# A change to a kernel

A Trainium2 kernel in Tile. Each change is traced through the code before it is run; then its result is given, and at the end why.

## The reference

~~~python
import jax, jax.numpy as jnp
from jax import lax
import numpy as np
D_MODEL = 1024
BATCH = 1
SEQ = 1024
DEPTH = 2
SB_HEADS = 8
SB_HEAD_DIM = 64
SB_WIDTH = SB_HEADS * SB_HEAD_DIM
MLA_HEADS = 8
MLA_NOPE_DIM = 64
MLA_ROPE_DIM = 32
MLA_V_DIM = 64
MLA_QK_DIM = MLA_NOPE_DIM + MLA_ROPE_DIM
MLA_Q_RANK = 384
MLA_KV_RANK = 256
MLA_WIDTH = MLA_HEADS * MLA_V_DIM
D_FF = 4 * D_MODEL
BLOCK_Q = 128
ROPE_THETA = 10000.0
NORM_EPS = 1e-6
N_MOD = 6
IN_WIDTHS = (SB_WIDTH, SB_WIDTH, SB_WIDTH, MLA_Q_RANK, MLA_KV_RANK, MLA_ROPE_DIM, D_MODEL, D_MODEL)
IN_DIM = sum(IN_WIDTHS)
kernel_name = "hybrid_stickbreaking_mla_sqrelu_adaln"
def _rms_norm(x, g):
    xf = x.astype(jnp.float32)
    y = xf * lax.rsqrt(jnp.mean(xf * xf, axis=-1, keepdims=True) + NORM_EPS)
    return y.astype(x.dtype) * g
def _split_cols(p, widths):
    outs, start = [], 0
    for w in widths:
        outs.append(p[..., start:start + w])
        start += w
    return outs
def _rope_tables(positions):
    inv_freq = 1.0 / (ROPE_THETA ** (jnp.arange(0, MLA_ROPE_DIM, 2, dtype=jnp.float32) / MLA_ROPE_DIM))
    ang = positions.astype(jnp.float32)[..., None] * inv_freq
    return jnp.cos(ang), jnp.sin(ang)
def _apply_rope(t, cos, sin):
    half = t.shape[-1] // 2
    t1, t2 = t[..., :half], t[..., half:]
    cs = cos[:, :, None, :].astype(t.dtype)
    sn = sin[:, :, None, :].astype(t.dtype)
    return jnp.concatenate([t1 * cs - t2 * sn, t2 * cs + t1 * sn], axis=-1)
def _stick_breaking_weights(z, mask):
    log_fail = jnp.where(mask, jax.nn.log_sigmoid(-z), 0.0)
    later = lax.cumsum(log_fail, axis=3, reverse=True) - log_fail
    return jnp.where(mask, jnp.exp(jax.nn.log_sigmoid(z) + later), 0.0)
def _softmax_weights(z, mask):
    return jax.nn.softmax(jnp.where(mask, z, -jnp.inf), axis=-1)
def _causal_block_attention(q, k, v, weight_fn, strict):
    seq = q.shape[1]
    scale = q.shape[-1] ** -0.5
    outs = []
    for t0 in range(0, seq, BLOCK_Q):
        end = t0 + BLOCK_Q
        z = jnp.einsum('bqhd,bkhd->bhqk', q[:, t0:end].astype(jnp.float32),
                       k[:, :end].astype(jnp.float32)) * scale
        t_idx = t0 + jnp.arange(BLOCK_Q)[:, None]
        s_idx = jnp.arange(end)[None, :]
        mask = (s_idx < t_idx) if strict else (s_idx <= t_idx)
        w = weight_fn(z, mask)
        outs.append(jnp.einsum('bhqk,bkhd->bqhd', w.astype(v.dtype), v[:, :end]))
    return jnp.concatenate(outs, axis=1)
def setup_inputs(seed: int = 0) -> dict:
    key = jax.random.key(seed)
    ks = jax.random.split(key, 20)
    def nrm(k, shape, fan_in):
        return jax.random.normal(k, shape, jnp.float32) * (fan_in ** -0.5)
    def gain(k, shape):
        return 1.0 + 0.05 * jax.random.normal(k, shape, jnp.float32)
    x = jax.random.normal(ks[0], (BATCH, SEQ, D_MODEL), jnp.float32)
    c = jax.random.normal(ks[1], (BATCH, D_MODEL), jnp.float32)
    offsets = jax.random.randint(ks[2], (BATCH, 1), 0, 1024, dtype=jnp.int32)
    positions = (offsets + jnp.arange(SEQ, dtype=jnp.int32)[None, :]).astype(jnp.int32)
    return {
        "x": x,
        "c": c,
        "positions": positions,
        "w_ada": nrm(ks[3], (DEPTH, D_MODEL, N_MOD * D_MODEL), D_MODEL),
        "b_ada": 0.02 * jax.random.normal(ks[4], (DEPTH, N_MOD * D_MODEL), jnp.float32),
        "g_mix_norm": gain(ks[5], (DEPTH, D_MODEL)),
        "w_in": nrm(ks[6], (DEPTH, D_MODEL, IN_DIM), D_MODEL),
        "g_q_lat": gain(ks[7], (DEPTH, MLA_Q_RANK)),
        "w_q_up": nrm(ks[8], (DEPTH, MLA_Q_RANK, MLA_HEADS * MLA_QK_DIM), MLA_Q_RANK),
        "g_kv_lat": gain(ks[9], (DEPTH, MLA_KV_RANK)),
        "w_kv_up": nrm(ks[10], (DEPTH, MLA_KV_RANK, MLA_HEADS * (MLA_NOPE_DIM + MLA_V_DIM)), MLA_KV_RANK),
        "w_sb_out": nrm(ks[11], (DEPTH, SB_WIDTH, D_MODEL), SB_WIDTH),
        "w_mla_out": nrm(ks[12], (DEPTH, MLA_WIDTH, D_MODEL), MLA_WIDTH),
        "w_mix_out": nrm(ks[13], (DEPTH, D_MODEL, D_MODEL), D_MODEL),
        "g_mlp_norm": gain(ks[14], (DEPTH, D_MODEL)),
        "w_up": nrm(ks[15], (DEPTH, D_MODEL, D_FF), D_MODEL),
        "w_down": nrm(ks[16], (DEPTH, D_FF, D_MODEL), D_FF),
        "g_final": gain(ks[17], (D_MODEL,)),
    }
def reference(x, c, positions, w_ada, b_ada, g_mix_norm, w_in, g_q_lat, w_q_up,
              g_kv_lat, w_kv_up, w_sb_out, w_mla_out, w_mix_out, g_mlp_norm,
              w_up, w_down, g_final):
    B, S, _ = x.shape
    cos, sin = _rope_tables(positions)
    c_act = jax.nn.silu(c)
    for l in range(DEPTH):
        mod = (c_act @ w_ada[l] + b_ada[l])[:, None, :]
        shift1, scale1, gate1, shift2, scale2, gate2 = jnp.split(mod, N_MOD, axis=-1)
        h = _rms_norm(x, g_mix_norm[l]) * (1.0 + scale1) + shift1
        p = h @ w_in[l]
        q_sb, k_sb, v_sb, q_lat, kv_lat, k_rope, gate_sb, gate_mla = _split_cols(p, IN_WIDTHS)
        o_sb = _causal_block_attention(
            q_sb.reshape(B, S, SB_HEADS, SB_HEAD_DIM),
            k_sb.reshape(B, S, SB_HEADS, SB_HEAD_DIM),
            v_sb.reshape(B, S, SB_HEADS, SB_HEAD_DIM),
            _stick_breaking_weights, strict=True)
        o_sb = o_sb.reshape(B, S, SB_WIDTH) @ w_sb_out[l]
        q = (_rms_norm(q_lat, g_q_lat[l]) @ w_q_up[l]).reshape(B, S, MLA_HEADS, MLA_QK_DIM)
        kv = (_rms_norm(kv_lat, g_kv_lat[l]) @ w_kv_up[l]).reshape(
            B, S, MLA_HEADS, MLA_NOPE_DIM + MLA_V_DIM)
        k_nope, v_mla = kv[..., :MLA_NOPE_DIM], kv[..., MLA_NOPE_DIM:]
        q_full = jnp.concatenate(
            [q[..., :MLA_NOPE_DIM], _apply_rope(q[..., MLA_NOPE_DIM:], cos, sin)], axis=-1)
        k_pe = _apply_rope(k_rope[:, :, None, :], cos, sin)
        k_full = jnp.concatenate(
            [k_nope, jnp.broadcast_to(k_pe, (B, S, MLA_HEADS, MLA_ROPE_DIM))], axis=-1)
        o_mla = _causal_block_attention(q_full, k_full, v_mla, _softmax_weights, strict=False)
        o_mla = o_mla.reshape(B, S, MLA_WIDTH) @ w_mla_out[l]
        merged = jax.nn.sigmoid(gate_sb) * o_sb + jax.nn.sigmoid(gate_mla) * o_mla
        x = x + gate1 * (merged @ w_mix_out[l])
        h = _rms_norm(x, g_mlp_norm[l]) * (1.0 + scale2) + shift2
        x = x + gate2 * (jnp.square(jax.nn.relu(h @ w_up[l])) @ w_down[l])
    return _rms_norm(x, g_final)
_drawn_inputs = setup_inputs
def setup_inputs(seed=0):
    import zlib
    import numpy as np
    out = dict(_drawn_inputs(seed))
    spreads = {}
    factors = {'g_q_lat': 8.0, 'g_kv_lat': 5.706}
    for name, (base, spread) in spreads.items():
        noise = np.random.default_rng([zlib.crc32(name.encode()), seed]).standard_normal(out[name].shape)
        drawn = base * np.exp(spread * noise) if base else spread * noise
        out[name] = __import__('jax').numpy.asarray(drawn.astype(out[name].dtype))
    for name, factor in factors.items():
        out[name] = (out[name] * factor).astype(out[name].dtype)
    return out
~~~

## The kernel

This version passes the check below. Parts that the changes do not touch are left out, as marked.

~~~python
import heapq
from contextlib import ExitStack
import numpy as np
import concourse.bass as bass
import concourse.tile as tile
from concourse import mybir
from concourse._compat import with_exitstack
F32 = mybir.dt.float32
F32R = mybir.dt.float32r
BF16 = mybir.dt.bfloat16
I32 = mybir.dt.int32
AF = mybir.ActivationFunctionType
# ... lines 13 to 16 left out
P = 128
S = 1024
D = 1024
KT = D // P
HALF = 512
DEPTH = 2
H = 8
HD = 64
QK_DIM = 96
QR = 384
KVR = 256
DFF = 4096
EPS = 1e-6
NEG = -1e30
# ... lines 31 to 43 stand in the diff
def cols(view):
    return view.rearrange("(k p) c -> p k c", p=P)
class View:
    def __init__(self, tile, chain=(), dims=None, box=None):
        self.tile, self.chain = tile, chain
        if box is None:
            dims = [(i, 0, n) for i, n in enumerate(tile.shape)]
            box = [(0, n) for n in tile.shape]
        self.dims, self.box = dims, box
    @property
    def shape(self):
        assert self.dims is not None
        return [b - a for _, a, b in self.dims]
    def __getitem__(self, key):
        chain = self.chain + (("__getitem__", (key,), {}),)
        if self.dims is None:
            return View(self.tile, chain, None, self.box)
        key = key if isinstance(key, tuple) else (key,)
        dims, box = [], list(self.box)
        for i, (d, a, b) in enumerate(self.dims):
# ... lines 64 to 67 left out
            if k.step is None or k.step > 0:
                lo, hi, step = k.indices(b - a)
                box[d] = (a + lo, a + hi)
                if step == 1:
                    dims.append((d, a + lo, a + hi))
                    continue
            return View(self.tile, chain, None, box)
        return View(self.tile, chain, dims, box)
    def _then(self, name, *a, keep=False, **k):
        return View(self.tile, self.chain + ((name, a, k),), self.dims if keep else None, self.box)
    def rearrange(self, *a, **k):
        return self._then("rearrange", *a, **k)
    def broadcast_to(self, *a):
        return self._then("broadcast_to", *a)
    def bitcast(self, dt):
        return self._then("bitcast", dt, keep=True)
    def resolve(self):
        ap = self.tile.get()
        for name, a, k in self.chain:
# ... lines 87 to 90 left out
        self.cls, self.shape, self.dtype, self.name = cls, list(shape), dtype, name
# ... lines 92 to 99 left out
    def rearrange(self, *a, **k):
        return View(self).rearrange(*a, **k)
# ... lines 102 to 105 left out
class Cls:
    def __init__(self, plan, name, slots, make):
        self.plan, self.name, self.slots, self.make = plan, name, list(slots), make
        self.tiles, self.next = [], 0
        for s in self.slots:
            plan.slot_users.setdefault(s, []).append(self)
class Op:
    __slots__ = ("i", "eng", "dur", "fn", "preds", "succs", "n", "ready", "start", "end", "dl", "news", "tiles", "func", "early")
# ... lines 114 to 130 left out
class Plan:
# ... lines 132 to 138 left out
    def tile(self, cls, shape, dtype, name):
        t = PTile(cls, shape, dtype, name)
        self.tiles.append(t)
        return t
    def record(self, engine, method, a, k):
# ... lines 144 to 146 left out
        for i, x in enumerate(a):
            if isinstance(x, View):
                (outs if i == 0 and "out" not in k else ins).append(x)
        for n, x in k.items():
            if isinstance(x, View):
                (outs if n in ("out", "accum_out") else ins).append(x)
        op = Op()
        op.i = len(self.ops)
        op.eng = ENG[engine]
# ... lines 156 to 241 left out
    def schedule(self):
# ... lines 243 to 296 left out
        while done < n:
# ... lines 298 to 307 left out
            for e in engines:
                while free[e] <= now + 1e-6:
                    fu, av = future[e], avail[e]
                    while fu and fu[0][0] <= now + 1e-6:
                        _, i = heapq.heappop(fu)
# ... lines 313 to 417 left out
class Trunk:
    def __init__(self, ctx, tc, I, out):
        self.I, self.out = I, out
# ... lines 421 to 432 left out
        slots = [f"s{i}" for i in range(46)]
        self.hs, self.ws, self.V = slots[:16], slots[16:22], slots[22:]
        self.T = self.cls("T", [f"t{i}" for i in range(6)])
# ... lines 436 to 450 left out
    def cls(self, name, slots):
        return Cls(self.plan, name, slots, self.make_sb)
    def weight_slots(self, *more):
        self.W = {"raw": self.cls("raw", self.ws[:2]), "parts": self.cls("parts", self.ws[2:] + [*more])}
    def vcls(self, name, *idx):
        return self.cls(name, [self.V[i] for i in idx])
    def tile(self, cls, shape, dtype=F32):
        self.uid += 1
        return self.plan.tile(cls, list(shape), dtype, f"{cls.name}_{self.uid}")
    def const(self, shape, dtype=F32):
        return self.tile(self.const_cls, shape, dtype)
    def full(self, cls, dtype=F32):
        return self.tile(cls, [P, S], dtype)
# ... lines 464 to 467 left out
    def dt(self, shape):
        return self.tile(self.dram_cls, shape)
# ... lines 470 to 488 left out
    def small_vectors(self):
        nc, I = self.nc, self.I
# ... lines 491 to 497 left out
        nc.scalar.copy(out=c, in_=ps)
# ... lines 499 to 503 left out
    def layer_vectors(self, l, bank):
        nc, I = self.nc, self.I
# ... lines 506 to 521 left out
    def rope_tables(self, tmp):
        nc, I = self.nc, self.I
# ... lines 524 to 527 left out
        for sl in HALVES:
# ... lines 529 to 564 left out
    def mod_finish(self, l, m, i=0, n=8):
        if m in (1, 4):
            dst = self.mod[l][:, m * 8 + i : m * 8 + i + n]
# ... lines 568 to 571 left out
    def modulation(self, l, parts):
        nc, I = self.nc, self.I
        if l not in self.mod:
            self.mod[l] = self.const([P, 48])
        def finish(m, c0, acc):
            hi, lo = (self.tile(self.A, [P, 256], F32R) for _ in range(2))
            nc.scalar.copy(out=hi, in_=acc)
            nc.gpsimd.tensor_sub(lo, acc, bc(hi))
            yield
            ps = self.bank("tp")
            for j in range(2):
                for i, t in enumerate((hi, lo)):
                    nc.tensor.matmul(
                        ps[:, 2 * j : 2 * j + 2], t[:, j * P : (j + 1) * P], self.ones[:, :2], start=i == 0, stop=i == 1
                    )
                    yield
            self.mod_sums(l, m * 8 + c0 // P, ps, 2)
            if c0 + 256 == D:
                self.mod_finish(l, m)
        before = iter(())
# ... lines 592 to 605 left out
        for _ in before:
# ... lines 607 to 610 left out
    def start(self, jobs):
        nc, I = self.nc, self.I
# ... lines 613 to 643 left out
        def modulate(k, src, sl):
            f = self.tmp()
            hi, lo = self.hh[k][:, sl], self.hl[k][:, sl]
# ... lines 647 to 650 left out
            nc.gpsimd.tensor_sub(lo, f, bc(hi))
        xin, scaled = load(0)
        a, b = HALVES
        turn(scaled, "pp", lambda k, ps: nc.scalar.copy(out=xT[k][:, b], in_=ps))
        turn(xin, "xps", lambda k, ps: nc.scalar.copy(out=xT[k][:, a], in_=ps))
        for c in range(2):
            for m in (1, 0):
                acc = self.tmp()
                for r in range(0, KT, 2):
                    w = self.tile(ac, [P, 2, HALF])
                    c0 = m * D + c * HALF
                    nc.sync.dma_start(out=w, in_=cols(I["w_ada"][0, r * P : (r + 2) * P, c0 : c0 + HALF]))
# ... lines 663 to 665 left out
                for j in range(4):
                    nc.tensor.matmul(
                        ps[:, 2 * j : 2 * j + 1], acc[:, j * P : (j + 1) * P], bc(self.ones[:, :1]), start=True, stop=True
# ... lines 669 to 671 left out
            if c == 0:
                ws = [job[0]() for job in jobs]
                banks = [self.bank("pp") for job in jobs]
            for k in range(4 * c, 4 * c + 4):
                modulate(k, xT[k][:, b], a)
                for ps, w in zip(banks, ws):
                    self.mm3_k(ps, w, self.hh, self.hl, a, k, KT)
# ... lines 679 to 681 left out
        turn(xin, "xps", lambda k, ps: nc.scalar.copy(out=xT[k][:, b], in_=ps))
        self.layer_vectors(1, "xps")
        self.psum("tp", "tp0", "tp1")
        return xT, ws, banks
# ... lines 686 to 693 left out
    def square_sum(self, acc, src, first, eng=None):
        nc = self.nc
        if first:
            nc.scalar.activation(out=acc, in_=src, func=AF.Square)
        else:
            sq = self.tmp()
            nc.scalar.activation(out=sq, in_=src, func=AF.Square)
            (eng or nc.vector).tensor_add(acc, acc, sq)
    def rstd(self, acc, width, tmp):
        nc = self.nc
        hi, lo = tmp(F32R), tmp(F32R)
        nc.scalar.copy(out=hi, in_=acc)
        nc.vector.tensor_sub(lo, acc, bc(hi))
        ps = self.bank("tp")
        nc.tensor.matmul(ps, self.ones, hi, start=True, stop=False)
        nc.tensor.matmul(ps, self.ones, lo, start=False, stop=True)
# ... lines 710 to 722 left out
    def new_h(self):
        self.H = self.cls("H", self.hs)
        h = [[self.tile(self.H, [P, 2, HALF], F32R) for k in range(KT)] for _ in HALVES]
        self.hh, self.hl = ([Part([h[hf][k][:, i] for hf in range(2)]) for k in range(KT)] for i in range(2))
    def norm_half(self, acc, xT, l, o, sl):
        R = self.rstd(acc, D, self.tmp)
        for k in range(KT):
            self.norm_tile(k, R, xT, l, o, sl)
    def norm_tile(self, k, R, xT, l, o, sl):
# ... lines 732 to 738 left out
        hi = self.hh[k][:, sl]
        nc.scalar.activation(out=hi, in_=t, func=AF.Identity, bias=shift)
        nc.vector.scalar_tensor_tensor(
            out=self.hl[k][:, sl], in0=t, scalar=shift, in1=bc(hi), op0=ALU.add, op1=ALU.subtract
        )
    def norm_blocks(self, acc, xT, l, o, hf, cf, cb):
        nc = self.nc
        R = self.rstd(acc, D, self.tmp)
        mod, sl = self.mod[l], HALVES[hf]
        fs, hs = [], []
        for b in range(4):
            f = self.tile(cf, [P, 2, HALF])
            for i in range(2):
                k = 2 * b + i
                shift, gs = mod[:, o + k : o + k + 1], mod[:, o + 8 + k : o + 9 + k]
                t = self.tmp()
                nc.vector.scalar_tensor_tensor(
                    out=t, in0=xT[k][:, sl], scalar=gs, in1=R, op0=ALU.mult, op1=ALU.mult
                )
                nc.scalar.activation(out=f[:, i], in_=t, func=AF.Identity, bias=shift)
# ... lines 759 to 768 stand in the diff
        for view, c0, c1 in pieces:
            self.nc.sync.dma_start(out=raw[:, :, c0:c1], in_=view)
        return self.split_w(raw, kt, width)
    def split_w(self, raw, kt, width=P):
        nc = self.nc
        hi, lo = (self.tile(self.W["parts"], [P, kt, width], F32R) for _ in range(2))
        nc.scalar.copy(out=hi, in_=raw)
        nc.gpsimd.tensor_sub(lo, raw, bc(hi))
        return hi, lo
# ... lines 778 to 781 left out
        mm(ps, a, xl[k][:, sl], start=False, stop=False)
        mm(ps, b, xh[k][:, sl], start=False, stop=k == kt - 1)
    def mm3(self, ps, w, xh, xl, sl, kt):
        for k in range(kt):
            self.mm3_k(ps, w, xh, xl, sl, k, kt)
    def product(self, a, b):
        ps = self.bank("pp")
# ... lines 789 to 834 stand in the diff
                for load, evac, m in jobs:
                    w = load()
                    ps = self.bank("pp")
                    self.mm3(ps[:m], w, xh, xl, sl, kt)
                    evac(ps, sl)
                    yield
        else:
            for load, evac, m in jobs:
                w = load()
                for sl in HALVES:
                    ps = self.bank("pp")
                    self.mm3(ps[:m], w, xh, xl, sl, kt)
                    evac(ps, sl)
                    yield
    def make_v(self, vd):
        nc = self.nc
        vT = self.full(self.c_vT)
        nc.sync.dma_start(out=vT, in_=vd)
        V = []
        for g in range(2):
# ... lines 855 to 863 left out
            hi, lo = v[:, :, 0:4:3, :], v[:, :, 1:3, :]
            nc.scalar.copy(out=hi, in_=ps)
            nc.vector.tensor_sub(lo, ps, bc(hi))
            V.append(v)
        return V
    def scores(self, j, passes, mask):
        nc = self.nc
        ps = self.bank("sc", (P, S))
        n = (j + 1) * P
        qs = slice(j * P, (j + 1) * P)
        for c0 in range(0, n, HALF):
            c1 = min(max(n, c0 + 256), c0 + HALF)
            for i, (q, k) in enumerate(passes):
# ... lines 877 to 882 left out
    def transposes(self, W, j, WT):
        nc = self.nc
        qo = (j % 2) * P
        for g in range(0, j + 1, 4):
# ... lines 887 to 894 left out
            nc.scalar.copy(out=hi, in_=ps[:, :c])
            nc.vector.tensor_sub(wl[:, :c, qo : qo + P], ps[:, :c], bc(hi))
    def new_wt(self, Q):
        WT = []
        for g in range((2 * Q + 2 + 3) // 4):
            WT.append([self.tile(c, [P, 4, 256], F32R) for c in (self.c_wth, self.c_wtl)])
        last = 2 * Q + 1
        for t in WT[last // 4]:
            self.nc.gpsimd.memset(bc(t[:, last % 4, 0:P]), 0.0)
        return WT
    def av(self, V, e, Q, WT, od):
# ... lines 906 to 908 left out
        for t in range(2):
            for kb in range(nk):
                nc.tensor.matmul(
                    acc, V[kb // 4][:, kb % 4, 2 * e : 2 * e + 2, :].rearrange("p a b -> p (a b)"),
# ... lines 913 to 918 left out
        nc.scalar.copy(out=o[mine], in_=acc[other])
        nc.vector.tensor_add(o[mine], acc[mine], o[mine])
        nc.sync.dma_start(out=od[mine, Q * 256 : (Q + 1) * 256], in_=o[mine])
    def sb_weights(self, ps, j):
        nc = self.nc
        n = (j + 1) * P
        F, W = self.full(self.c_F), self.full(self.c_W)
        nc.scalar.activation(out=F[:, :n], in_=ps[:, :n], func=AF.Sigmoid, scale=-0.125)
        nc.scalar.activation(out=W[:, :n], in_=ps[:, :n], func=AF.Sigmoid, scale=0.125)
# ... lines 928 to 931 left out
    def mla_weights(self, ps, j):
# ... lines 933 to 935 left out
        W = self.full(self.c_W)
# ... lines 937 to 943 left out
        if j in ON_ACT:
            nc.scalar.activation(out=W[:, :n], in_=W[:, :n], func=AF.Copy, scale=st[:, 3:4])
# ... lines 946 to 948 left out
    def attend(self, heads, v, weights, mask, od):
# ... lines 950 to 952 left out
        V = None
        LAG = 2
        for i in range(len(units) + LAG + 1):
# ... lines 956 to 961 left out
            if i == 0:
                V = v()
            if LAG <= i < len(units) + LAG:
# ... lines 965 to 967 left out
                self.transposes(Ws.pop(i - LAG), j, WTs[(h, j // 2)])
            if i >= LAG + 1:
                h, j = units[i - LAG - 1]
                if j % 2 == 1:
                    self.av(V, h, j // 2, WTs.pop((h, j // 2)), od)
            yield
    def keep(self, dst, func=AF.Copy):
        def evac(ps, sl):
            g = self.tmp()
            self.nc.scalar.activation(out=g, in_=ps, func=func)
            self.nc.sync.dma_start(out=dst[:, sl], in_=g)
        return evac
    def keep_split(self, d, tmp=None):
        def evac(ps, sl):
            hi, lo = (tmp or self.tmp)(F32R), (tmp or self.tmp)(F32R)
            self.nc.scalar.copy(out=hi, in_=ps)
            self.nc.vector.tensor_sub(lo, ps, bc(hi))
            self.nc.sync.dma_start(out=d[0, :, sl], in_=bc(hi))
            self.nc.sync.dma_start(out=d[1, :, sl], in_=bc(lo))
        return evac
    def two(self):
        return self.dt([2, P, S])
    def layer(self, l, xT, ssq, before):
        nc, I = self.nc, self.I
        win = lambda c0, n=P: cols(I["w_in"][l, :, c0 : c0 + n])
        win_w = lambda c0: lambda: self.load_w([(win(c0), 0, P)], KT)
        self.new_h()
        hh, hl = self.hh, self.hl
        qd, kd, vd, md, gd, od = {}, {}, {}, {}, {}, {}
        def qkv(p):
            qd[p], kd[p], vd[p] = self.two(), self.two(), self.dt([P, S])
            return [
                (win_w(p * P), self.keep_split(qd[p]), P),
                (win_w(512 + p * P), self.keep_split(kd[p]), P),
                (win_w(1024 + p * P), self.keep(vd[p]), P),
# ... lines 1003 to 1009 stand in the diff
        ltmp = lambda dtype=F32: self.tile(c_lt, [P, HALF], dtype)
        def lat_evac(m):
            b, first = (0, m == 0) if m < 3 else (1, m == 3)
            def evac(ps, sl):
                t = raw[m][:, sl]
                nc.scalar.copy(out=t, in_=ps)
                i = b, sl.start // HALF
                if first:
                    acc[i] = ltmp()
                    nc.scalar.activation(out=acc[i], in_=t, func=AF.Square)
                else:
                    sq = ltmp()
                    nc.scalar.activation(out=sq, in_=t, func=AF.Square)
                    nc.vector.tensor_add(acc[i], acc[i], sq)
            return evac
        def rope(ps, sl, n, out):
# ... lines 1026 to 1030 left out
            hi, lo = ltmp(F32R), ltmp(F32R)
            nc.scalar.copy(out=hi, in_=a)
            nc.vector.tensor_sub(lo, a, bc(hi))
            for i, t in enumerate((hi, lo)):
                for r in (0, 64) if n < 64 else (0,):
                    m = n if n < 64 else P
                    o = r // 64 * n
                    nc.sync.dma_start(out=out[i, o : o + m, sl], in_=bc(t[r : r + m]))
        kr = 2176
        def kr_w():
            raw = self.tile(self.W["raw"], [P, KT, P])
# ... lines 1042 to 1044 left out
            return self.split_w(raw, KT)
        def lat_norm(b, tiles, width, g):
            for hf, sl in enumerate(HALVES):
                R = self.rstd(acc[b, hf], width, ltmp)
                for i in tiles:
# ... lines 1050 to 1053 left out
                    nc.scalar.copy(out=lath[i][:, sl], in_=t)
                    nc.vector.tensor_sub(latl[i][:, sl], t, bc(lath[i][:, sl]))
        jobs = [(win_w(1536 + m * P), lat_evac(m), P) for m in range(5)]
        if l == 0:
            xT, ws, banks = self.start(jobs[:4])
        else:
            self.norm_half(ssq[0], xT, l, 0, HALVES[0])
            for _ in before:
                pass
            self.norm_half(ssq[1], xT, l, 0, HALVES[1])
        c_raw, c_lh, c_cs = self.vcls("lraw", *range(18, 23)), self.vcls("lh", *range(8, 13)), self.vcls("cs", 13, 14)
        raw = [self.full(c_raw) for i in range(5)]
        lath = [self.full(c_lh, F32R) for i in range(5)]
        c_ll = self.vcls("ll", *range(5))
        latl = [self.full(c_ll, F32R) for i in range(5)]
        c_lt = self.vcls("lt", 15, 16, 17, 23, *range(5, 8))
        x_d = [self.dt([P, S]) for k in range(KT)]
        for k in range(KT):
            nc.sync.dma_start(out=x_d[k], in_=xT[k])
        if l == 0:
            for (_, evac, _), ps in zip(jobs, banks):
                evac(ps, HALVES[0])
            for (_, evac, _), w in zip(jobs, ws):
                ps = self.bank("pp")
                self.mm3(ps, w, hh, hl, HALVES[1], KT)
                evac(ps, HALVES[1])
        self.weight_slots()
        if l > 0:
            for _ in self.linear(jobs[:4], hh, hl, KT, halves_first=True):
                pass
        for _ in self.linear(jobs[4:], hh, hl, KT):
            pass
        if l == 0:
            self.rope_tables(ltmp)
        cos, sin = self.full(c_cs), self.full(c_cs)
        nc.sync.dma_start(out=cos, in_=self.cos_d)
        nc.sync.dma_start(out=sin, in_=self.sin_d)
# ... lines 1091 to 1102 stand in the diff
            nc.sync.dma_start(out=raw, in_=cols(src[l, k0 * P : k1 * P, c0 : c0 + nh * width]))
            hi, lo = (self.tile(cls, raw.shape, F32R) for _ in range(2))
            o = 0
            for a, b in groups:
                n = nh * (b - a)
                view = lambda t: t[:, :, o : o + n].rearrange("p k (h c) -> p k h c", h=nh)
                x = raw.rearrange("p k (h c) -> p k h c", h=nh)[:, :, :, a:b]
                nc.scalar.copy(out=view(hi), in_=x)
                nc.gpsimd.tensor_sub(view(lo), x, view(bc(hi)))
                o += n
            return [(hi[:, k], lo[:, k]) for k in range(k1 - k0)]
        def q_parts(g):
            groups = ((0, 64), (64, 80), (80, 96))
            r = []
            for k0, k1 in ((0, 2), (2, 3)):
                r += by_heads(I["w_q_up"], k0, k1, g * 4 * QK_DIM, 4, QK_DIM, groups, c_qp)
            return r
        def kv_parts(p):
            return by_heads(I["w_kv_up"], 0, 2, 256 * p, 2, P, ((0, 64), (64, 128)), self.W["parts"])
        part = lambda w, c: lambda: [tuple(t[:, c : c + P] for t in k) for k in w]
        for p in range(4):
            mq[p], mk[p], mv[p] = self.two(), self.two(), self.dt([P, S])
# ... lines 1125 to 1127 left out
            for _ in self.linear([(q_w, self.keep_split(mq[p], ltmp), P)], lath, latl, 3):
                pass
            wkv = kv_parts(p)
            k_w, v_w = part(wkv, 0), part(wkv, P)
            kv_jobs = [(k_w, self.keep_split(mk[p], ltmp), P), (v_w, self.keep(mv[p]), P)]
            for _ in self.linear(kv_jobs, lath[3:], latl[3:], 2):
                pass
            if p % 2 == 0:
                g = p // 2
                qr_d[g] = self.two()
                w = part(wq, 2 * P)()
                for sl in HALVES:
# ... lines 1140 to 1180 stand in the diff
                r = slice(e * HD, (e + 1) * HD)
                q, k1, k2 = (self.full(self.c_q, F32R) for _ in range(3))
                nc.sync.dma_start(out=bc(q), in_=qd[p][:, r])
                for i, dst in enumerate((k1, k2)):
                    nc.sync.dma_start(out=bc(dst), in_=kd[p][i : i + 1, r].broadcast_to([2, HD, S]))
                return [(q, k1), (q, k2)]
            return load
        def mla_head(p, e):
            def load():
# ... lines 1190 to 1193 left out
                for i in range(2):
                    q, k = (self.tile(self.c_q, [QK_DIM, S], F32R) for _ in range(2))
                    nc.sync.dma_start(out=bc(q[0:HD]), in_=mq[p][i, r])
                    nc.sync.dma_start(out=bc(q[HD : HD + 16]), in_=qr_d[h // 4][i, rr[0]])
                    nc.sync.dma_start(out=bc(q[HD + 16 : QK_DIM]), in_=qr_d[h // 4][i, rr[1]])
                    nc.sync.dma_start(out=bc(k[0:HD]), in_=mk[p][i, r])
                    nc.sync.dma_start(out=bc(k[HD:QK_DIM]), in_=kpe_d[i])
# ... lines 1201 to 1204 left out
        self.c_V, self.c_vT = self.vcls("V", 21, 22, 23, 7), self.vcls("vT", 5)
        self.c_W = self.vcls("W", 6, 13, 14)
        self.c_wth, self.c_wtl = self.vcls("wth", 0, 2, 4, 16), self.vcls("wtl", 1, 3, 15, 17)
        q_slots = [*range(8, 13), 18, 19, 20]
        def outputs(b):
            his, los = [], []
            for p in range(4):
                hi, lo = self.full(self.H, F32R), self.full(self.H, F32R)
                for sl in HALVES:
                    t = self.tmp()
                    nc.sync.dma_start(out=t, in_=od[b, p][:, sl])
                    nc.scalar.copy(out=hi[:, sl], in_=t)
                    nc.vector.tensor_sub(lo[:, sl], t, bc(hi[:, sl]))
                his.append(hi)
                los.append(lo)
# ... lines 1220 to 1222 left out
        def sb_out():
            def evac(m):
                sd[m] = self.dt([P, S])
                def f(ps, sl):
                    g = self.tmp()
                    nc.sync.dma_start(out=g, in_=gd[m][:, sl])
                    nc.vector.tensor_mul(g, ps, g)
                    nc.sync.dma_start(out=sd[m][:, sl], in_=g)
                return f
# ... lines 1232 to 1238 stand in the diff
            ("mla", mla_head, self.mla_weights, self.mask_c, mv, MLA_STEPS),
        ):
            if name == "sb":
                self.c_q, self.c_F = self.vcls("sq", *q_slots[:6]), self.vcls("F", *q_slots[6:])
            else:
                self.c_q = self.vcls("mq", *q_slots)
                fill = self.chain([fill, sb_out()])
            for p in range(4):
                od[name, p] = self.dt([P, S])
                a = self.attend([head(p, e) for e in range(2)], lambda: self.make_v(vals[p]), weights, mask, od[name, p])
                self.interleave(a, 19, fill, steps[p], ada)
        for _ in self.chain([fill, ada]):
            pass
        self.wide_banks()
        xT = self.new_x()
        c_m = self.vcls("merged", *range(8, 24))
        mh, ml = [], []
        for k in range(KT):
            mh.append(self.full(c_m, F32R))
            ml.append(self.full(c_m, F32R))
        def merge(m):
            def evac(ps, sl):
# ... lines 1261 to 1266 stand in the diff
                nc.vector.tensor_sub(ml[m][:, sl], t, bc(mh[m][:, sl]))
            return evac
        oh, ol = outputs("mla")
        for _ in self.linear([(out_w(I["w_mla_out"], m), merge(m), P) for m in range(KT)], oh, ol, 4):
            pass
        for k in range(KT):
            nc.sync.dma_start(out=xT[k], in_=x_d[k])
        def update(m, go, ssq):
            g = self.mod[l][:, go + m : go + m + 1]
            def evac(ps, sl):
                x = xT[m][:, sl]
                nc.vector.scalar_tensor_tensor(out=x, in0=ps, scalar=g, in1=x, op0=ALU.mult, op1=ALU.add)
                if ssq is not None:
                    self.square_sum(ssq[sl.start // HALF], x, m == 0)
            return evac
        ssq = [self.tmp(), self.tmp()]
        mix_w = lambda m: lambda: self.load_w([(cols(I["w_mix_out"][l, :, m * P : (m + 1) * P]), 0, P)], KT)
        steps = self.linear([(mix_w(m), update(m, 16, ssq), P) for m in range(KT)], mh, ml, KT, halves_first=True)
        for _ in range(KT):
            next(steps)
        V, hs = self.V, self.hs
        c_f, c_b1 = self.cls("hf", hs[:8]), self.cls("b1", hs[8:])
        c_b12, c_b22 = self.cls("b12", V[8:12]), self.cls("b22", V[12:16])
        c_t13, c_t24 = self.cls("t13", V[16:]), self.cls("t24", V[:8])
        f0, h0 = self.norm_blocks(ssq[0], xT, l, 24, 0, c_f, (c_b1, c_b1))
        for _ in steps:
            pass
        f1, h1 = self.norm_blocks(ssq[1], xT, l, 24, 1, c_f, (c_b12, c_b22))
# ... lines 1295 to 1302 stand in the diff
        def hidden(f):
            where = (0, 7) if f % 2 == 0 else (1, 2)
            def evac(ps, sl):
                r = self.tmp()
                nc.scalar.activation(out=r, in_=ps, func=AF.Relu)
                nc.vector.tensor_mul(r, r, r)
                nc.sync.dma_start(out=hid[f // 2][:, where[sl.start // HALF]], in_=r)
            return evac
        def combine(m, u, v):
            ua, ub, va, vb = u[:, :HALF], u[:, HALF:], v[:, :HALF], v[:, HALF:]
            nc.vector.tensor_sub(vb, vb, ub)
            nc.vector.tensor_sub(ub, ub, ua)
            nc.vector.tensor_add(ua, vb, ua)
            nc.vector.tensor_sub(va, va, ua)
            for i, t in ((3, u), (5, v)):
                nc.sync.dma_start(out=hid[m][:, i : i + 2], in_=t.rearrange("p (a b) -> p a b", a=2))
        up_w = lambda f: lambda: self.load_w([(cols(I["w_up"][l, :, f * P : (f + 1) * P]), 0, P)], KT)
        for _ in self.linear([(up_w(f), hidden(f), P) for f in range(4)], xh, xl, KT, halves_first=True):
# ... lines 1321 to 1344 stand in the diff
            next(steps)
            next(ada, None)
        for _ in ada:
            pass
        return self.xT, ssq, steps
    def down(self, l, hid, x_d, ssq):
        nc = self.nc
        xT = self.xT = self.new_x()
        c_w, c_b, c_s = self.cls("wr", self.hs), self.cls("bo", self.V[8:]), self.cls("ws", self.ws)
        N = 8
# ... lines 1355 to 1367 left out
        def operand(c, i):
            if i in blocks:
                o, e = blocks[i]
                for p in range(4):
                    v = self.I["w_down"][l, c * 2 * N * P : (c + 1) * 2 * N * P, (2 * p + o) * P : (2 * p + o + 1) * P]
# ... lines 1373 to 1375 left out
            for j in range(N):
                t, h = self.tmp(), self.tile(c_b, [P, 2, HALF], F32R)
                nc.sync.dma_start(out=t, in_=hid[c * N + j][:, products[i][0]])
                nc.scalar.copy(out=h[:, 0], in_=t)
                nc.vector.tensor_sub(h[:, 1], t, bc(h[:, 0]))
                B.append(h)
# ... lines 1382 to 1384 left out
        for n, (c, i) in enumerate(order):
            now, B = B, operand(*order[n + 1]) if n + 1 < len(order) else None
            for p in range(4):
# ... lines 1388 to 1397 left out
                hi, lo = (self.tile(c_s, [P, N, P], F32R) for _ in range(2))
                nc.scalar.copy(out=hi, in_=w)
                nc.gpsimd.tensor_sub(lo, w, bc(hi))
                ps = self.bank("pp")
                mm = nc.tensor.matmul
                for k in range(N):
                    mm(ps, hi[:, k, :], now[k][:, 0], start=k == 0, stop=False)
                    mm(ps, hi[:, k, :], now[k][:, 1], start=False, stop=False)
                    mm(ps, lo[:, k, :], now[k][:, 0], start=False, stop=k == N - 1)
                for o, hf in products[i][1]:
                    m = 2 * p + o
                    x = xT[m][:, HALVES[hf]]
                    if (m, hf) not in loaded:
                        loaded.add((m, hf))
                        nc.sync.dma_start(out=x, in_=x_d[m][:, HALVES[hf]])
                    g = self.mod[l][:, 40 + m : 41 + m]
                    nc.vector.scalar_tensor_tensor(out=x, in0=ps, scalar=g, in1=x, op0=ALU.mult, op1=ALU.add)
                    if c == 1 and i == last[o, hf]:
                        self.square_sum(ssq[hf], x, p == 0 and o == 1)
                yield
    def pair_weights(self, w, c_raw, cls):
        nc = self.nc
        r = []
        for i in range(2):
            t = self.tile(c_raw, [P, 4, 256])
            nc.sync.dma_start(out=t, in_=cols(w[i * HALF : (i + 1) * HALF]))
            r.append(t)
        a11, a21, a12, a22 = (t[:, :, i * P : (i + 1) * P] for t in r for i in range(2))
        s1, s2, s3, s4 = (self.tile(self.T, [P, 4, P]) for _ in range(4))
        nc.vector.tensor_add(s1, a21, a22)
        nc.vector.tensor_sub(s2, s1, a11)
        nc.vector.tensor_sub(s3, a11, a21)
        nc.vector.tensor_sub(s4, a12, s2)
        out = []
        for pair in ((a11, s2), (s3, s1), (a22, a12), (s4,)):
            if len(pair) == 2:
                his, los = (self.tile(cls, [P, 2, 4, P], F32R) for _ in range(2))
                parts = [(his[:, i], los[:, i]) for i in range(2)]
            else:
                t = self.tile(cls, [P, 2, 4, P], F32R)
                parts = [(t[:, 0], t[:, 1])]
            for src, (hi, lo) in zip(pair, parts):
                nc.scalar.copy(out=hi, in_=src)
                nc.gpsimd.tensor_sub(lo, src, bc(hi))
                out.append((hi, lo))
        a11, s2, s3, s1, a22, a12, s4 = out
        return a11, s3, a12, a22, s1, s2, s4
    @staticmethod
    def chain(gens):
        for g in gens:
            yield from g
    @staticmethod
    def interleave(a, na, b, nb, c):
        done = 0
        for i, _ in enumerate(a):
# ... lines 1453 to 1501 left out
def kernel(**inputs):
# ... lines 1503 to 1505 left out
    arrays, I = {}, {}
    for name in _INS + ["rope_const"]:
        a = rope_const() if name == "rope_const" else np.ascontiguousarray(inputs[name])
        arrays[f"in_{name}"] = a
        I[name] = nc.dram_tensor(f"in_{name}", a.shape, mybir.dt.from_np(a.dtype), kind="ExternalInput").ap()
# ... lines 1511 to 1515 left out
~~~

## The check

Each version is built for the chip and then run in the instruction-level simulator with its race detector on. The run must end, and the outputs must be finite and agree with the reference within bounds. A version can fail by a data race, a semaphore race, a deadlock, NaN or inf, wrong values, a read of memory that it has not written, or a refusal by the build. The simulator fills memory that was never written with NaN and refuses most reads of bytes that still belong to an earlier tile. Tile gives a tile its slot at its first write; tiles of one tag take their slots in the order in which the code first writes them, while other ready work may be reordered; a deadlock over slots is found when the kernel is built.

## Change 1, to the kernel above

~~~diff
--- before.py
+++ after.py
@@ -31,13 +31,8 @@
 TWO_PI = 6.283185307179586
 MAGIC = 12582912.0
 HALVES = (slice(0, HALF), slice(HALF, S))
-SB_STEPS = (4, 4, 4, 4)
-MLA_STEPS = (5, 5, 5, 4)
-GATES = 8
-MID = 3
-CHAIN = 6
-LOOP = 0
-LATE = 3
+SB_STEPS = (6, 6, 6, 6)
+MLA_STEPS = (4, 4, 2, 6)
 ON_ACT = (0, 2, 4, 6)
 def bc(ap):
     return ap.bitcast(F32)
@@ -759,10 +754,10 @@
             fs.append(f)
             hs.append(self.split_block(f, cb[b // 2]))
         return fs, hs
-    def split_block(self, f, cls, eng=None):
+    def split_block(self, f, cls):
         hi, lo = (self.tile(cls, [P, 2, HALF], F32R) for _ in range(2))
         self.nc.scalar.copy(out=hi, in_=f)
-        (eng or self.nc.vector).tensor_sub(lo, f, bc(hi))
+        self.nc.vector.tensor_sub(lo, f, bc(hi))
         return hi, lo
     def load_w(self, pieces, kt, width=P):
         raw = self.tile(self.W["raw"], [P, kt, width])
@@ -789,46 +784,11 @@
         mm = self.nc.tensor.matmul
         for k in range(4):
             ah, al = a[0][:, k, :], a[1][:, k, :]
-            bh, bl = b[k]
+            bh, bl = (t[:, k % 2] for t in b[k // 2])
             mm(ps, ah, bh, start=k == 0, stop=False)
             mm(ps, ah, bl, start=False, stop=False)
             mm(ps, al, bh, start=False, stop=k == 3)
         return ps
-    def right_operands(self, f0, f1, c13, c24):
-        T = {}
-        for out, a, b, dst, cls in ((1, 2, 0, 0, c13), (3, 3, 2, 2, c13), (2, 3, 0, 3, c24), (4, 3, 1, 1, c24)):
-            T[out] = []
-            for j in range(2):
-                t = [f0[j], f0[2 + j], f1[j], f1[2 + j]]
-                self.nc.vector.tensor_sub(t[dst], t[a], t[b])
-                hi, lo = self.split_block(t[dst], cls, self.nc.gpsimd)
-                T[out] += [(hi[:, i], lo[:, i]) for i in range(2)]
-        return T
-    def strassen(self, jobs, B11, B21, B22, T, c_raw, c_parts, c_u, ada):
-        nc = self.nc
-        for w, finish in jobs:
-            a, S3, c, d, S1, S2, S4 = self.pair_weights(w, c_raw, c_parts)
-            u, v = self.full(c_u), self.full(c_u)
-            next(ada, None)
-            p1 = self.product(a, B11)
-            nc.scalar.copy(out=u[:, :HALF], in_=p1)
-            p6 = self.product(S2, T[2])
-            nc.vector.tensor_add(u[:, HALF:], p6, u[:, :HALF])
-            next(ada, None)
-            p7 = self.product(S3, T[3])
-            nc.vector.tensor_add(v[:, :HALF], p7, u[:, HALF:])
-            p5 = self.product(S1, T[1])
-            nc.vector.tensor_add(v[:, HALF:], p5, v[:, :HALF])
-            nc.vector.tensor_add(u[:, HALF:], p5, u[:, HALF:])
-            next(ada, None)
-            p4 = self.product(d, T[4])
-            nc.vector.tensor_sub(v[:, :HALF], v[:, :HALF], p4)
-            p2 = self.product(c, B21)
-            nc.vector.tensor_add(u[:, :HALF], p2, u[:, :HALF])
-            next(ada, None)
-            p3 = self.product(S4, B22)
-            nc.vector.tensor_add(u[:, HALF:], p3, u[:, HALF:])
-            finish(u, v)
     def linear(self, jobs, xh, xl, kt, halves_first=False):
         if halves_first:
             for sl in HALVES:
@@ -1003,7 +963,7 @@
             ]
         def gate(m):
             gd[m] = self.dt([P, S])
-            return (win_w(2208 + m * P), self.keep(gd[m], AF.Sigmoid), P)
+            return (win_w(2208 + m * P), self.keep(gd[m], AF.Sigmoid if m < 8 else AF.Copy), P)
         kpe_d = self.dt([2, 32, S])
         qr_d, mq, mk, mv = {}, {}, {}, {}
         acc = {}
@@ -1091,12 +1051,8 @@
         lat_norm(0, range(0, 3), QR, "g_q_lat")
         lat_norm(1, range(3, 5), KVR, "g_kv_lat")
         kr_job = (kr_w, lambda ps, sl: rope(ps, sl, 16, kpe_d), P)
-        rest = [gate(m) for m in range(GATES, 16)]
-        mid = qkv(0) + rest[:MID] + qkv(1)
-        rest = rest[MID:]
-        for _ in self.linear([kr_job] + mid[:CHAIN], hh, hl, KT):
+        for _ in self.linear([kr_job] + qkv(0) + [gate(m) for m in range(4)], hh, hl, KT):
             pass
-        mid = mid[CHAIN:]
         c_qp, c_lt = self.vcls("qp", 16, 17, *range(18, 24)), self.vcls("lt2", 15, 5, 6, 7)
         def by_heads(src, k0, k1, c0, nh, width, groups, cls):
             raw = self.tile(self.W["raw"], [P, k1 - k0, nh * width])
@@ -1140,41 +1096,8 @@
                     ps = self.bank("pp")
                     self.mm3(ps, w, lath, latl, sl, 3)
                     rope(ps, sl, 64, qr_d[g])
-            if p < LOOP:
-                for _ in self.linear([mid.pop(0)], hh, hl, KT):
-                    pass
-        for _ in self.linear(mid[:-LATE], hh, hl, KT):
-            pass
-        c_f = self.vcls("hf", *range(8, 16))
-        fs = []
-        for sl in HALVES:
-            fs.append([])
-            for b in range(4):
-                f = self.tile(c_f, [P, 2, HALF])
-                for i in range(2):
-                    nc.vector.tensor_add(f[:, i], bc(hh[2 * b + i][:, sl]), bc(hl[2 * b + i][:, sl]))
-                fs[-1].append(f)
-        T = self.right_operands(*fs, self.vcls("t13", *range(16, 24)), self.vcls("t24", *range(8)))
-        for _ in self.linear(mid[-LATE:], hh, hl, KT):
-            pass
-        def gates(m):
-            gd[m], gd[m + 1] = self.dt([P, S]), self.dt([P, S])
-            def finish(*uv):
-                for i, t in enumerate(uv):
-                    nc.scalar.activation(out=t, in_=t, func=AF.Sigmoid)
-                    nc.sync.dma_start(out=gd[m + i], in_=t)
-            return finish
-        B11, B21, B22 = (
-            [(hh[k][:, sl], hl[k][:, sl]) for k in ks]
-            for ks, sl in ((range(4), HALVES[0]), (range(4, 8), HALVES[0]), (range(4, 8), HALVES[1]))
-        )
-        g0 = 2208
-        pairs = [(I["w_in"][l, :, g0 + m * P : g0 + (m + 2) * P], gates(m)) for m in range(0, GATES, 2)]
-        slots = self.ws + self.V[8:16]
-        self.strassen(
-            pairs, B11, B21, B22, T, self.cls("pr", slots[:2]), self.cls("pw", slots[2:11]), self.cls("u", slots[11:]), iter(())
-        )
-        self.weight_slots()
+            for _ in self.linear([gate(4 + p)], hh, hl, KT):
+                pass
         self.attention_banks()
         def sb_head(p, e):
             def load():
@@ -1232,7 +1155,9 @@
             oh, ol = outputs("sb")
             yield from self.linear([(out_w(I["w_sb_out"], m), evac(m), P) for m in range(KT)], oh, ol, 4)
         sd = {}
-        fill = self.linear(qkv(2) + qkv(3) + rest, hh, hl, KT)
+        fill = [self.linear(qkv(p + 1), hh, hl, KT) for p in range(3)]
+        fill += [self.linear([gate(m) for m in range(8, 16)], hh, hl, KT)]
+        fill = self.chain(fill)
         ada = self.modulation(0, [2, 3, 4, 5]) if l == 0 else iter(())
         for name, head, weights, mask, vals, steps in (
             ("sb", sb_head, self.sb_weights, self.mask_s, vd, SB_STEPS),
@@ -1261,6 +1186,7 @@
                 g, t = self.tmp(), self.tmp()
                 nc.sync.dma_start(out=g, in_=gd[m + 8][:, sl])
                 nc.sync.dma_start(out=t, in_=sd[m][:, sl])
+                nc.scalar.activation(out=g, in_=g, func=AF.Sigmoid)
                 nc.vector.tensor_mul(g, ps, g)
                 nc.vector.tensor_add(t, g, t)
                 nc.scalar.copy(out=mh[m][:, sl], in_=t)
@@ -1295,8 +1221,14 @@
         for k in range(KT):
             nc.sync.dma_start(out=x_d[k], in_=xT[k])
         xh, xl = ([Part([h[k // 2][i][:, k % 2] for h in (h0, h1)]) for k in range(KT)] for i in range(2))
-        T = self.right_operands(f0, f1, c_t13, c_t24)
-        B11, B21, B22 = ([(t[0][:, i], t[1][:, i]) for t in h for i in range(2)] for h in (h0[:2], h0[2:], h1[2:]))
+        T = {}
+        for out, a, b, dst, cls in ((1, 2, 0, 0, c_t13), (3, 3, 2, 2, c_t13), (2, 3, 0, 3, c_t24), (4, 3, 1, 1, c_t24)):
+            T[out] = []
+            for j in range(2):
+                t = [f0[j], f0[2 + j], f1[j], f1[2 + j]]
+                nc.vector.tensor_sub(t[dst], t[a], t[b])
+                T[out].append(self.split_block(t[dst], cls))
+        B11, B21, B22 = h0[:2], h0[2:], h1[2:]
         NP = DFF // P // 2
         hid = [self.dt([P, 8, HALF]) for m in range(NP)]
         ada = self.modulation(l + 1, range(6)) if l + 1 < DEPTH else iter(())
@@ -1321,24 +1253,41 @@
             pass
         wslots = self.ws + hs[:8] + V[8:12]
         c_pr, c_pw, c_u = self.cls("pr", wslots[:2]), self.cls("pw", wslots[2:14]), self.cls("u", wslots[14:])
-        def store(m):
-            def finish(u, v):
-                for t in (v, u):
-                    nc.scalar.activation(out=t, in_=t, func=AF.Relu)
-                    nc.scalar.activation(out=t, in_=t, func=AF.Square)
-                nc.sync.dma_start(out=hid[m][:, 0], in_=u[:, :HALF])
-                nc.sync.dma_start(out=hid[m][:, 1:3], in_=v.rearrange("p (a b) -> p a b", a=2))
-                combine(m, u, v)
-                if m in (3, 5):
-                    u, v = self.full(c_u), self.full(c_u)
-                    i = m // 2 - 1
-                    nc.sync.dma_start(out=u[:, :HALF], in_=hid[i][:, 0])
-                    nc.sync.dma_start(out=u[:, HALF:], in_=hid[i][:, 7])
-                    nc.sync.dma_start(out=v.rearrange("p (a b) -> p a b", a=2), in_=hid[i][:, 1:3])
-                    combine(i, u, v)
-            return finish
-        pairs = [(I["w_up"][l, :, 2 * m * P : 2 * (m + 1) * P], store(m)) for m in range(2, NP)]
-        self.strassen(pairs, B11, B21, B22, T, c_pr, c_pw, c_u, ada)
+        for m in range(2, DFF // P // 2):
+            a, S3, c, d, S1, S2, S4 = self.pair_weights(I["w_up"][l, :, 2 * m * P : 2 * (m + 1) * P], c_pr, c_pw)
+            u, v = self.full(c_u), self.full(c_u)
+            next(ada, None)
+            p1 = self.product(a, B11)
+            nc.scalar.copy(out=u[:, :HALF], in_=p1)
+            p6 = self.product(S2, T[2])
+            nc.vector.tensor_add(u[:, HALF:], p6, u[:, :HALF])
+            next(ada, None)
+            p7 = self.product(S3, T[3])
+            nc.vector.tensor_add(v[:, :HALF], p7, u[:, HALF:])
+            p5 = self.product(S1, T[1])
+            nc.vector.tensor_add(v[:, HALF:], p5, v[:, :HALF])
+            nc.vector.tensor_add(u[:, HALF:], p5, u[:, HALF:])
+            next(ada, None)
+            p4 = self.product(d, T[4])
+            nc.vector.tensor_sub(v[:, :HALF], v[:, :HALF], p4)
+            p2 = self.product(c, B21)
+            nc.vector.tensor_add(u[:, :HALF], p2, u[:, :HALF])
+            next(ada, None)
+            p3 = self.product(S4, B22)
+            nc.vector.tensor_add(u[:, HALF:], p3, u[:, HALF:])
+            for t in (v, u):
+                nc.scalar.activation(out=t, in_=t, func=AF.Relu)
+                nc.scalar.activation(out=t, in_=t, func=AF.Square)
+            nc.sync.dma_start(out=hid[m][:, 0], in_=u[:, :HALF])
+            nc.sync.dma_start(out=hid[m][:, 1:3], in_=v.rearrange("p (a b) -> p a b", a=2))
+            combine(m, u, v)
+            if m in (3, 5):
+                u, v = self.full(c_u), self.full(c_u)
+                i = m // 2 - 1
+                nc.sync.dma_start(out=u[:, :HALF], in_=hid[i][:, 0])
+                nc.sync.dma_start(out=u[:, HALF:], in_=hid[i][:, 7])
+                nc.sync.dma_start(out=v.rearrange("p (a b) -> p a b", a=2), in_=hid[i][:, 1:3])
+                combine(i, u, v)
         ssq = [self.tmp(), self.tmp()]
         steps = self.down(l, hid, x_d, ssq)
         for _ in range(48):
~~~

### Trace

1. Hunks in order.
 - Constants: `SB_STEPS` becomes 6,6,6,6 and `MLA_STEPS` 4,4,2,6; `GATES`, `MID`, `CHAIN`, `LOOP`, `LATE` go.
 - `split_block` loses `eng`; its subtraction is on the vector engine.
 - `product` indexes `b[k // 2]` with `[:, k % 2]`; `right_operands` and `strassen` go.
 - `gate(m)` stores a sigmoid for m < 8 and a raw copy for m >= 8.
 - The first linear takes `kr_job`, `qkv(0)` and gates 0..3; the `p` loop adds gate 4+p; the Strassen gate block, with classes hf, t13, t24, pr, pw, u and a second `weight_slots()`, goes.
 - `fill` becomes qkv(1), qkv(2), qkv(3), then gates 8..15, chained.
 - `merge` gains an in-place Sigmoid on `g`.
 - The MLP builds `T` inline, with `B11, B21, B22` as slices of blocks.
 - The MLP pair loop is inlined.

2. Deleted names. `GATES`, `MID`, `CHAIN`, `LOOP`, `LATE`, `rest` and `mid` appear in the printed code only in lines the diff removes. `right_operands` had two callers and `strassen` two, all four removed. The `eng` argument of `split_block` was given only in `right_operands`; `norm_blocks` calls `self.split_block(f, cb[b // 2])`. No dangling name in the printed lines.

3. `product` and its operands. Does the shape of `b` fit `b[k // 2]`? `split_block` returns `hi, lo`, each [P, 2, HALF], and `norm_blocks` appends one pair per block b of 0..3, so `h0[:2]` is two pairs. For k=0: `b[0]`, index 0; k=1: `b[0]`, index 1; k=3: `b[1]`, index 1. Each is [P, 512], unpacked into `bh, bl` at once. `h0[2:]` covers k-tiles 4..7 of half 0, and `h1[2:]` covers 4..7 of half 1, as the old comprehension gave. `T[out]` holds two pairs, one per j. Output is 512 fp32 columns, one 2 KiB bank, with `start` on k == 0 and the last `stop` on k == 3. Closed.

4. Inline `T`. For (1, 2, 0, 0): `t[0] = t[2] - t[0]`, so f0[j] becomes f1[j]-f0[j]. For (3, 3, 2, 2): f1[j] becomes f1[2+j]-f1[j], after its first use. For (2, 3, 0, 3): f1[2+j] becomes f1[2+j] minus the already changed f0[j]. For (4, 3, 1, 1): f0[2+j] becomes the changed f1[2+j] minus f0[2+j]. The tuple list and order equal those in the removed helper. Tiles: two outs x two j x hi and lo = 8 for `c_t13` over `V[16:]`, 8 slots, and 8 for `c_t24` over `V[:8]`. No class needs a ninth tile. The subtraction on the vector engine has SBUF operands and the form `norm_blocks` already uses; all start at partition 0, so no quadrant mismatch arises.

5. MLP loop. For m=2: `pair_weights` yields `a, S3, c, d, S1, S2, S4`; u and v are filled p1, p6, p7, p5, p4, p2, p3 in the same sequence as the removed method. Relu and Square follow, then the stores of `u[:, :HALF]` and `v`, then `combine(m, u, v)`. At m=3, `i = 0`; at m=5, `i = 1`: the pairs f=0..3 written by `hidden` to `hid[0]`, `hid[1]` at indices 0, 7 and 1, 2. They are read back from exactly those. `c_u` has 18-14 = 4 slots; u, v plus the reload pair make 4. Last trip m=15 stores `hid[15]`, of NP=16. The new layer locals `a`, `c`, `d`, `u`, `v`, `i`: `combine` and `update` take their own parameters, and `hidden` uses `f`; no printed later closure reads a clobbered one.

6. Gates. Does every `gd[m]` get written once and in the right form? First linear: m=0..3. Loop p=0..3: m=4..7. Fill: m=8..15. `win_w(2208 + m * P)` starts gate_sb at 2208 (1536+384+256+32) and gate_mla at 3232, m=8. `sb_out` multiplies `ps` by `gd[0..7]`, stored as sigmoid. `merge` reads `gd[m + 8]`, stored raw, and now applies `AF.Sigmoid` before `tensor_mul`. Exactly one sigmoid each. The in-place activation reads and writes the same full [P, HALF] range; the DMA before it and the multiply after are seen through `g`. Closed.

7. Order of fill against attention. `qkv(1)`..`qkv(3)` and the gates are called eagerly inside the lists, so `qd`, `kd`, `vd`, `gd` have entries before use. Are the data recorded before the heads read them? One qkv is 3 jobs x 2 halves = 6 yields. `attend` has 16 units plus LAG 2 plus 1 = 19 trips, matching `19`. Pair p=0 needs qkv(0), done early. With 6 steps in p=0, qkv(1) is complete before p=1; likewise qkv(2) before p=2 and qkv(3) before p=3. There is no slack. The body of `interleave` is left out; yet the earlier counts needed 12 steps by the start of p=3 out of 4+4+4, also no slack, so it does deliver its full count over 19 trips for nb=4. For nb=6 the same arithmetic is expected, with that small reserve.

8. Rest of fill. p=3 of sb takes 6 of 16 gate steps; MLA 4+4+2 = 10 ends the gates. The 6 steps of p=3 then enter `sb_out`, 16 steps, and the remainder is drained by `for _ in self.chain([fill, ada])`. `outputs("sb")` takes 8 tiles of `self.H`, whose slots hold hh and hl; could they still be needed? In the chain every gate matmul precedes `sb_out`, so the last readers of hh and hl are recorded earlier. Its input `od["sb", p]` was written in the sb pass. Closed.

9. Slots after the removed block. Without the second `weight_slots()`, `self.W` stays the object made after `start`: raw on ws[:2], parts on ws[2:]. A gate job needs one raw and two parts; `wkv` is two parts, last read in `kv_jobs` before the gate of that p. No job holds more than the 4 parts. V slots: lath 8..12 and latl 0..4 are last read in the p loop; sq takes 8..12 and 18, wth/wtl 0..4 and 15..17, V 21..23 and 7. qp (16..23) is last read by the p=3 projections. Each takeover follows the last reader in code order, and no newly added class overlaps. The removed classes only shortened this chain. A possible wait cycle is not found.

10. PSUM. Gates use `bank("pp")` by way of `linear`, before `attention_banks()`, as other projections do. `keep` reads it on the scalar engine into a tmp, then DMAs from SBUF; the Trainium skill's PSUM page forbids DMA from PSUM, and none occurs.

11. Numerics. Gates now come from three passes of hi/lo products instead of Strassen sums, with fewer cancellations; nothing can widen the error.

12. Weighing: the riskiest new access is the load of `qd[p]`, `kd[p]` and `vd[p]` at the start of sb pair p, resting on `SB_STEPS = (6, 6, 6, 6)` equal to the 6 yields of one qkv. The count closes, with only the unseen rounding in `interleave` left. All other hunks restore equivalent arithmetic on classes with enough slots. The forecast is a pass.

Verdict before the run: it passes the check (chance of passing: 94 in 100).

### Result

The version passed the check.

## Why change 1 passed

A near version produced NaN or inf:

~~~text
NonfiniteError: dram_460_3100 has 65536 nan elements, 50%
~~~

From that version to this one:

~~~diff
--- before.py
+++ after.py
@@ -32,6 +32,6 @@
 MAGIC = 12582912.0
 HALVES = (slice(0, HALF), slice(HALF, S))
-SB_STEPS = (5, 6, 6, 6)
-MLA_STEPS = (4, 4, 4, 6)
+SB_STEPS = (6, 6, 6, 6)
+MLA_STEPS = (4, 4, 2, 6)
 ON_ACT = (0, 2, 4, 6)
 def bc(ap):
~~~

The change could most easily have broken at the hand-off of one head pair's projections to attention. In the earlier kernel `mid[-LATE:]` ran all of qkv(1) before attention; now `fill` makes it during pair p=0. `linear` yields after each `evac`, so one qkv is 3 jobs x 2 halves = 6 steps. `SB_STEPS = (6, 6, 6, 6)` grants exactly 6 before p=1, 12 before p=2 and 18 before p=3.

The near version granted 5 at p=0. That covers both halves of q and k and only half 0 of v. `make_v` then issues `nc.sync.dma_start(out=vT, in_=vd)` over all of [P, S] at the start of p=1, before the sixth step is recorded, so columns 512 to 1023 are unwritten and hold NaN. The message fits: 128 x 512 = 65536 elements, 50% of 128 x 1024. A q or k tensor is [2, P, S], and `keep_split` writes both parts of a half in one step, so the first 4 steps write q and k whole. The tensor is therefore likely `vd[1]`, although the name is not printed.

The rule fits the failure, though the dependency lines of `record` are left out: dependencies follow recorded order, and a read recorded before its write gets no wait. The changed `MLA_STEPS` does not bear on this: those steps come after all qkv work. A chip run is not run.

The trace in hindsight. The forecast was right. Step 7 decided it: 6 yields per qkv against 6 steps per pair, with "There is no slack", which is exactly the margin the near version lost. Step 10 was false in part: it placed the gates before `attention_banks()`, but gates 8 to 15 stand in `fill`, which is stepped after that call, as are qkv(1) to qkv(3); the conclusion that no DMA touches PSUM does not depend on it. Step 11 was too broad: only gates 0 to 7 came from Strassen sums before, while gates 8 to 15 already went through `linear`. Step 7 rested partly on a guess, "For nb=6 the same arithmetic is expected", because the body of `interleave` is left out; the pass, beside the near version's failure with 5, settles that all 6 are delivered in p=0. Step 11's "nothing can widen the error" was asserted without a sum; the result settles only that the outputs stay within bounds. The slot takeovers in step 9, followed through partly unprinted allocation code, built without a deadlock.

To carry over. When producer work is moved into a generator that is interleaved with its consumer, count its yields against the steps granted before the first consuming load, for each tensor and half, since one step too few leaves the last half unwritten.
